# Two-layer trunk: gated linear attention, dilated attention, convolutional gated feed-forward, RMS norms

A Trainium2 kernel in Tile, and a series of changes to it. Each change is traced through the code, then its result is given.

The kernel runs 256 tokens of width 2048 through a gated linear attention layer and a dilated attention layer, each followed by a feed-forward block, and keeps the residual transposed in `hT` until the last feed-forward block copies it to `htok`. `Weights` streams the weight matrices listed in `order`, in that order: the sync queue loads `raw` tiles, and ScalarE and VectorE split them into F32R pairs `wh` and `wl`. `proj_t` and `proj_n` multiply these pairs with split activations from `xpool`, accumulate in PSUM tiles of `acc`, and hand the sums to an `evac` function. `Tasks` interleaves norms, gates, scores and softmax with the weight stream, since each `W.get` runs the tasks that are due. Tile orders accesses through tile dependencies and tag slots, and `keep_in_program_order` pins the opening phase.

## The inputs

The reference program's inputs, by name, type and shape:

~~~text
x: float32 [1, 256, 2048]
attn_norm: float32 [2, 2048]
gla_w_in: float32 [1, 2048, 6160]
gla_w_a2: float32 [1, 16, 1024]
gla_b_a2: float32 [1, 1024]
gla_head_norm: float32 [1, 512]
gla_w_out: float32 [1, 2048, 2048]
kv_norm: float32 [2048]
w_kv: float32 [2048, 4096]
dsa_w_q: float32 [1, 2048, 6144]
dsa_w_out: float32 [1, 2048, 2048]
ffn_norm: float32 [2, 2048]
ffn_w_up: float32 [2, 2048, 11264]
ffn_conv_w: float32 [2, 3, 5632]
ffn_conv_b: float32 [2, 5632]
ffn_w_down: float32 [2, 5632, 2048]
final_norm: float32 [2048]
~~~

## The kernel

This version passes the check below.

~~~python
import itertools
from contextlib import ExitStack
import concourse.bass as bass
from concourse import mybir
from concourse.masks import make_identity
from concourse._compat import with_exitstack
F32 = mybir.dt.float32
F32R = mybir.dt.float32r
AF = mybir.ActivationFunctionType
ALU = mybir.AluOpType
AX = mybir.AxisListType
PSUM = bass.MemoryType.PSUM
P = 128
D = 2048
KT = D // P
T = 256
DEPTH = 2
GH = 4
GK = 1024
GV = 2048
DK = GK // GH
DV = GV // GH
RANK = 16
GNORM = 16.0
CH = 64
AH = 16
HD = 128
NBR = 3
DILATIONS = (1, 4, 16)
KEYS_BACK = 128
DFF = 5632
FFT = DFF // P
EPS = 1e-6
NEG = -1.0e30
C2 = 2
LOOK = 5
DOWN_GROUPS = ((0, 3), (3, 6), (6, 9), (9, 11))
G_ATT0, G_FFN0, G_KV, G_ATT1, G_FFN1, G_HN, G_CONV = 0, 16, 32, 48, 64, 80, 84
PK_COLS = G_CONV + 2 * 4 * FFT
def slopes():
    import numpy as np
    start = 2.0 ** (-8.0 / AH)
    return [float(np.float32(start ** (i + 1))) for i in range(AH)]
class Tasks:
    def __init__(self):
        self.now = 0
        self.seq = 0
        self.todo = []
    def later(self, chunks, fn):
        self.seq += 1
        self.todo.append((self.now + chunks, self.seq, fn))
    def tick(self):
        while True:
            due = sorted(t for t in self.todo if t[0] <= self.now)
            if not due:
                break
            self.todo.remove(due[0])
            due[0][2]()
        self.now += 1
class Weights:
    def __init__(self, tc, pool, order, tasks):
        self.tc = tc
        self.nc = tc.nc
        self.pool = pool
        self.order = order
        self.tasks = tasks
        self.ready = []
        self.raw = []
        self.used = 0
    def load(self):
        i = len(self.raw)
        key, src, r0, c0 = self.order[i]
        v = src[r0 : r0 + 2 * C2 * P, c0 : c0 + 512].rearrange("(k p) n -> p k n", p=P)
        if i % 2 == 0:
            self.pair = self.pool.tile([P, 2 * C2, 512], F32, tag="raw", name=f"raw{i}", bufs=3)
        t = self.pair
        if i == 0:
            for k in range(C2):
                self.nc.sync.dma_start(t[:, k, :], v[:, k, :])
        elif i < 4:
            k = C2 * (i % 2)
            v = src[r0 : r0 + C2 * P, c0 : c0 + 512].rearrange("(k p) n -> p k n", p=P)
            self.nc.sync.dma_start(t[:, k : k + C2, :], v)
        else:
            self.nc.sync.dma_start(t, v)
            self.raw.append(t[:, :C2, :])
            self.raw.append(t[:, C2:, :])
            return
        self.raw.append(t[:, C2 * (i % 2) : C2 * (i % 2) + C2, :])
    def split(self):
        i = len(self.ready)
        raw = self.raw[i]
        wh = self.pool.tile([P, C2, 512], F32R, tag="wh", name=f"wh{i}", bufs=4)
        wl = self.pool.tile([P, C2, 512], F32R, tag="wl", name=f"wl{i}", bufs=4)
        if i < KT // C2:
            keep = self.tc.keep_in_program_order
            for k in range(C2):
                for n in self.operand(C2 * i + k):
                    keep(n)
                keep(self.nc.scalar.activation(wh[:, k, :], raw[:, k, :], AF.Copy))
                keep(self.nc.vector.tensor_sub(
                    wl[:, k, :], raw[:, k, :], wh[:, k, :].bitcast(F32)
                ))
            keep(self.keep_x(C2 * i))
        else:
            a = self.nc.scalar.activation(wh, raw, AF.Copy)
            v = self.nc.vector.tensor_sub(wl, raw, wh.bitcast(F32))
            if i < KT // C2 + 4:
                self.tc.keep_in_program_order(a)
                self.tc.keep_in_program_order(v)
        self.raw[i] = None
        self.ready.append((wh, wl))
    def between(self, n):
        self.transposes(n + 1)
        if n + 1 < KT // C2:
            self.split()
    def get(self, key):
        self.tasks.tick()
        assert self.order[self.used][0] == key, (self.order[self.used][0], key)
        n = self.used
        if n == 0:
            self.transposes(0)
        while len(self.raw) < min(n + LOOK, len(self.order)):
            self.load()
        while len(self.ready) < min(n + (1 if n < KT // C2 - 1 else 3), len(self.order)):
            self.split()
        w = self.ready[n]
        self.ready[n] = None
        self.used += 1
        return w
@with_exitstack
def trunk_kernel(ctx, tc, x, pk, w_a, wa2b, w_in, w_gout, w_kv, w_q, w_aout, w_up, w_down,
                 fnorm, tri_in, dist_in, out):
    nc = tc.nc
    S = ctx.enter_context
    const = S(tc.tile_pool(name="const", bufs=1))
    small = S(tc.tile_pool(name="small", bufs=2))
    xpool = S(tc.tile_pool(name="xpool", bufs=32))
    wpool = S(tc.tile_pool(name="wpool", bufs=4))
    acc = S(tc.tile_pool(name="acc", bufs=6, space=PSUM))
    misc = S(tc.tile_pool(name="misc", bufs=2, space=PSUM))
    order = []
    def plan(key, src, r0, nkt, c0):
        for k in range(0, nkt, C2):
            order.append(((key, c0, r0 + k * P), src, r0 + k * P, c0))
    for j in range(2):
        plan("in", w_in, 0, KT, GK + 512 * j)
    for j in range(4):
        plan("in", w_in, 0, KT, 2 * GK + 512 * j)
    for j in range(2):
        plan("in", w_in, 0, KT, 512 * j)
    for j in range(4):
        plan("in", w_in, 0, KT, 2 * GK + GV + 512 * j)
    out_parts = [(j, 0, KT) for j in range(4)]
    late_parts = [(0, 0, 12), (1, 0, 12), (0, 12, KT), (1, 12, KT), (2, 0, KT), (3, 0, KT)]
    for j, k0, k1 in out_parts:
        plan("gout", w_gout, k0 * P, k1 - k0, 512 * j)
    def plan_ffn(l):
        for g0, g1 in DOWN_GROUPS:
            for i in range(g0, g1):
                plan(f"up{l}", w_up[l], 0, KT, DFF + 512 * i)
                plan(f"up{l}", w_up[l], 0, KT, 512 * i)
            for j in range(4):
                plan(f"down{l}", w_down[l], 512 * g0, 4 * (g1 - g0), 512 * j)
    plan_ffn(0)
    for j in range(8):
        plan("kv", w_kv, 0, KT, 512 * j)
    for j in range(4):
        for b in range(NBR):
            plan("q", w_q, 0, KT, D * b + 512 * j)
    for j, k0, k1 in late_parts:
        plan("aout", w_aout, k0 * P, k1 - k0, 512 * j)
    plan_ffn(1)
    tasks = Tasks()
    later = tasks.later
    W = Weights(tc, wpool, order, tasks)
    ident = const.tile([P, P], F32, name="ident")
    make_identity(nc, ident)
    pks = const.tile([P, PK_COLS], F32, name="pks")
    nc.scalar.dma_start(pks[:, :G_CONV], pk[:, :G_CONV])
    ones = const.tile([P, P], F32, name="ones")
    nc.vector.memset(ones, 1.0)
    epsc = const.tile([P, 1], F32, name="epsc")
    nc.vector.memset(epsc, EPS)
    warm = const.tile([P, 1], F32, name="warm")
    nc.scalar.activation(warm, epsc, AF.Sqrt)
    pw = misc.tile([P, 512], F32, tag="m", name="pw")
    def warm_up(n):
        for _ in range(n):
            tc.keep_in_program_order(
                nc.tensor.matmul(pw[:, :P], ones, ones, start=True, stop=True)
            )
    warm_up(5)
    hT = const.tile([P, KT, T], F32, name="hT")
    def newton_rsqrt(dst, ss, n, inv, name):
        v = small.tile([P, n], F32, tag=f"nv{n}", name=name + "v")
        s = small.tile([P, n], F32, tag=f"ns{n}", name=name + "s")
        nc.scalar.activation(s, ss, AF.Sqrt, bias=epsc, scale=inv)
        nc.vector.tensor_scalar(v, ss, inv, EPS, ALU.mult, ALU.add)
        nc.vector.reciprocal(dst, s)
        if n == 1:
            nc.vector.scalar_tensor_tensor(s, dst, v, dst, ALU.mult, ALU.mult)
        else:
            nc.vector.tensor_mul(s, dst, dst)
            nc.vector.tensor_mul(s, s, v)
        nc.vector.tensor_scalar(s, s, -0.5, 1.5, ALU.mult, ALU.add)
        nc.vector.tensor_mul(dst, dst, s)
    class Norm:
        def __init__(self, name):
            self.name = name
            self.acc = None
            self.rb = self.rt = None
        def add(self, k):
            sq = small.tile([P, 2, T], F32, tag="sq", name=f"{self.name}sq{k}", bufs=2)
            nc.scalar.activation(sq, hT[:, k : k + 2, :], AF.Square)
            if self.acc is None:
                self.acc = sq
            else:
                nc.vector.tensor_add(self.acc, self.acc, sq)
        def sums(self):
            ps = misc.tile([P, 512], F32, tag="m", name=self.name + "ps")
            for h in range(2):
                for a in range(2):
                    nc.tensor.matmul(
                        ps[:, h : h + 1], self.acc[:, a, h * P : (h + 1) * P], ones[:, 0:1],
                        start=(a == 0), stop=(a == 1),
                    )
            self.root(ps[:, :2])
        def root(self, ss):
            self.rt = small.tile([P, 2], F32, tag="rt", name=self.name + "rt")
            newton_rsqrt(self.rt, ss, 2, 1.0 / D, self.name)
            self.dg = []
            for h in range(2):
                dg = small.tile([P, P], F32, tag="dg", name=f"{self.name}dg{h}", bufs=2)
                nc.vector.tensor_scalar(dg, ident, self.rt[:, h : h + 1], None, ALU.mult)
                self.dg.append(dg)
        def spread(self):
            pb = misc.tile([P, 512], F32, tag="m", name=self.name + "pb")
            for h in range(2):
                nc.tensor.matmul(
                    pb[:, h * P : (h + 1) * P], ones, self.dg[h], start=True, stop=True
                )
            self.rb = small.tile([P, T], F32, tag="rb", name=self.name + "rb")
            nc.scalar.activation(self.rb, pb[:, :T], AF.Copy)
        def schedule(self):
            later(1, self.sums)
            later(3, self.spread)
    def split_scaled(dst, src, gain):
        a = nc.scalar.activation(dst[:, 0, :], src, AF.Copy, scale=gain)
        v = nc.vector.scalar_tensor_tensor(
            dst[:, 1, :], src, gain, dst[:, 0, :].bitcast(F32), ALU.mult, ALU.subtract
        )
        return a, v
    def make_x(k, goff, name):
        t = xpool.tile([P, 2, T], F32R, tag="x", name=f"{name}{k}")
        split_scaled(t, hT[:, k, :], pks[:, goff + k : goff + k + 1])
        return t
    def proj_t(key, xs, c0, r0, evac, first=False, k0=0, k1=None):
        k1 = len(xs) if k1 is None else k1
        ps = [acc.tile([P, 512], F32, tag="a", name=f"pt_{key}_{c0}_{r0}_{i}") for i in range(4)]
        for k in range(k0, k1, C2):
            wh, wl = W.get((key, c0, r0 + (k - k0) * P))
            for i, kk in itertools.product(range(4), range(C2)) if not first else [
                (i, kk) for kk in range(C2) for i in range(4)
            ]:
                if first and (i, kk) == (0, 1):
                    W.between(k // C2)
                xk = xs[k + kk]
                st, sp = k + kk == k0, k + kk == k1 - 1
                cs = slice(i * P, (i + 1) * P)
                pin = tc.keep_in_program_order if first else lambda n: n
                pin(nc.tensor.matmul(
                    ps[i], wh[:, kk, cs], xk.rearrange("p a t -> p (a t)"), start=st, stop=False
                ))
                pin(nc.tensor.matmul(
                    ps[i][:, T:], wl[:, kk, cs], xk[:, 0, :], start=False, stop=sp
                ))
        for i in range(4):
            evac(i, ps[i][:, :T], ps[i][:, T:])
    def proj_last(key, xs, c0, r0, evac):
        nkt = len(xs)
        ws = [W.get((key, c0, r0 + k * P)) for k in range(0, nkt, C2)]
        for h, n0, n1 in ((0, 0, 512), (1, 0, 256), (1, 256, 512)):
            ps = acc.tile([P, 512], F32, tag="a", name=f"pl_{key}_{c0}_{r0}_{h}_{n0}")
            pv = ps[:, : n1 - n0]
            hs = slice(h * P, (h + 1) * P)
            for k in range(nkt):
                wh, wl = ws[k // C2]
                wh, wl = wh[:, k % C2, n0:n1], wl[:, k % C2, n0:n1]
                nc.tensor.matmul(pv, xs[k][:, 0, hs], wh, start=(k == 0), stop=False)
                nc.tensor.matmul(pv, xs[k][:, 0, hs], wl, start=False, stop=False)
                nc.tensor.matmul(pv, xs[k][:, 1, hs], wh, start=False, stop=(k == nkt - 1))
            evac(h, pv, n0, n1)
    def proj_n(key, xs, c0, r0, evac):
        nkt = len(xs)
        ps = [acc.tile([P, 512], F32, tag="a", name=f"pn_{key}_{c0}_{r0}_{i}") for i in range(2)]
        for k in range(0, nkt, C2):
            wh, wl = W.get((key, c0, r0 + k * P))
            for h in range(2):
                for kk in range(C2):
                    xk = xs[k + kk]
                    st, sp = k + kk == 0, k + kk == nkt - 1
                    hs = slice(h * P, (h + 1) * P)
                    nc.tensor.matmul(ps[h], xk[:, 0, hs], wh[:, kk, :], start=st, stop=False)
                    nc.tensor.matmul(ps[h], xk[:, 0, hs], wl[:, kk, :], start=False, stop=False)
                    nc.tensor.matmul(ps[h], xk[:, 1, hs], wh[:, kk, :], start=False, stop=sp)
        for h in range(2):
            evac(h, ps[h])
    def combine(pool, hi, lo, scale, dst, name, bufs=3):
        t = pool.tile([P, T], F32, tag="cmb", name=name, bufs=bufs)
        nc.scalar.activation(t, lo, AF.Copy)
        nc.vector.tensor_add(t, t, hi)
        nc.vector.tensor_mul(dst, t, scale)
    def residual(j, i, hi, lo):
        b = 4 * j + i
        nc.vector.tensor_add(hT[:, b, :], hT[:, b, :], hi)
        nc.vector.tensor_add(hT[:, b, :], hT[:, b, :], lo)
    def gla():
        g = ExitStack()
        pool = g.enter_context(tc.tile_pool(name="gla", bufs=1))
        xtok = pool.tile([P, 2, D], F32, tag="xv", name="xtok")
        xv = x.rearrange("(h p) d -> p h d", p=P)
        ssx = pool.tile([P, 2, 4], F32, name="ssx")
        norm = Norm("n0")
        xs = [None] * KT
        def load_x(k):
            nc.sync.dma_start(xtok[:, :, k * P : (k + 2) * P], xv[:, :, k * P : (k + 2) * P])
        for n in range(4):
            load_x(2 * n)
            W.load()
        load_x(8)
        load_x(10)
        W.load()
        load_x(12)
        load_x(14)
        keep = tc.keep_in_program_order
        xps = {}
        def transpose_x(k):
            ps = (misc if k % 4 == 0 else acc).tile(
                [P, 512], F32, tag="m" if k % 4 == 0 else "a", name=f"xt{k}"
            )
            for kk in range(2):
                for h in range(2):
                    keep(nc.tensor.transpose(
                        ps[:, kk * T + h * P : kk * T + (h + 1) * P],
                        xtok[:, h, (k + kk) * P : (k + kk + 1) * P],
                        ident,
                    ))
            xps[k] = ps
        def transposes(n):
            if n == 0:
                transpose_x(0)
                warm_up(3)
            else:
                for k in (2, 4) if n == 1 else (2 * n + 2,):
                    if k < KT:
                        transpose_x(k)
        def operand(k):
            xs[k] = xpool.tile([P, 2, T], F32R, tag="x", name=f"x0_{k}")
            ps = xps[k - k % 2][:, (k % 2) * T : (k % 2 + 1) * T]
            return split_scaled(xs[k], ps, pks[:, G_ATT0 + k : G_ATT0 + k + 1])
        def keep_x(k):
            return nc.scalar.activation(
                hT[:, k : k + 2, :].rearrange("p k t -> p (k t)"), xps[k], AF.Copy
            )
        W.transposes, W.operand, W.keep_x = transposes, operand, keep_x
        def squares(k):
            for h in range(2):
                sq = small.tile([P, 512], F32, tag="sq", name=f"xsq{k}{h}", bufs=2)
                keep(nc.scalar.activation(
                    sq, xtok[:, h, k * P : (k + 4) * P], AF.Square,
                    accum_out=ssx[:, h, k // 4 : k // 4 + 1],
                ))
        wa = pool.tile([P, KT, RANK], F32, name="wa")
        wa2 = []
        tri = pool.tile([P, P], F32, name="tri")
        kT = pool.tile([P, 8, T], F32, name="kT")
        eT = pool.tile([P, 8, T], F32, name="eT")
        el = pool.tile([P, 8, 4], F32, name="el")
        a_tok = pool.tile([P, 2, RANK], F32, name="a_tok")
        aT = pool.tile([RANK + 1, T], F32, name="aT")
        st = {}
        ls = {}
        e2 = {}
        def load_consts():
            nc.gpsimd.dma_start(wa, w_a)
            for c in range(2):
                t = pool.tile([P, 512], F32, tag="t2", name=f"wa2{c}", bufs=8)
                nc.gpsimd.dma_start(t[: RANK + 1, :], wa2b[:, c * 512 : (c + 1) * 512])
                wa2.append(t)
            nc.gpsimd.dma_start(tri, tri_in)
            nc.gpsimd.dma_start(pks[:, G_CONV:], pk[:, G_CONV:])
        def gain_a():
            nc.vector.tensor_mul(
                wa, wa, pks[:, G_ATT0 : G_ATT0 + KT].unsqueeze(2).to_broadcast([P, KT, RANK])
            )
            nc.vector.memset(aT, 1.0)
        def stats():
            sst = small.tile([P, 2], F32, tag="sst", name="sst0")
            for h in range(2):
                nc.vector.reduce_sum(sst[:, h : h + 1], ssx[:, h, :], axis=AX.X)
            norm.root(sst)
        def gate_a(h, q):
            if h == 0 and q == 0:
                st["pa"] = misc.tile([P, 512], F32, tag="m", name="pa")
            for k in range(4 * q, 4 * q + 4):
                nc.tensor.matmul(
                    st["pa"][:, 64 * h : 64 * h + RANK],
                    hT[:, k, h * P : (h + 1) * P],
                    wa[:, k, :],
                    start=(k == 0),
                    stop=(k == KT - 1),
                )
            if q == 3:
                nc.vector.tensor_scalar(
                    a_tok[:, h, :], st["pa"][:, 64 * h : 64 * h + RANK], norm.rt[:, h : h + 1],
                    None, ALU.mult,
                )
        def gate_t():
            pat = misc.tile([P, 512], F32, tag="m", name="pat")
            for h in range(2):
                nc.tensor.transpose(pat[:RANK, h * P : (h + 1) * P], a_tok[:, h, :], ident)
            nc.vector.tensor_copy(aT[:RANK, :], pat[:RANK, :T])
        def gate_z(c):
            for h in range(2):
                pz = misc.tile([P, 512], F32, tag="m", name=f"pz{h}{c}")
                nc.tensor.matmul(
                    pz, aT[:, h * P : (h + 1) * P], wa2[c][: RANK + 1, :],
                    start=True, stop=True,
                )
                t = pool.tile([P, 512], F32, tag="t2", name=f"ab{h}{c}", bufs=8)
                z = pool.tile([P, 512], F32, tag="t2", name=f"ls{h}{c}", bufs=8)
                nc.scalar.activation(t, pz, AF.Abs)
                nc.vector.tensor_scalar(z, pz, 0.0, None, ALU.min)
                ls[h, c] = z, t
        def gate_exp():
            for z, t in ls.values():
                keep(nc.scalar.activation(t, t, AF.Exp, scale=-1.0))
        def gate_ln():
            for z, t in ls.values():
                keep(nc.scalar.activation(t, t, AF.Ln, bias=ones[:, 0:1]))
                nc.vector.tensor_sub(z, z, t)
        def decay(jp):
            pc = misc.tile([P, 512], F32, tag="m", name=f"cum{jp}")
            for jj in range(2):
                c, o = divmod((2 * jp + jj) * P, 512)
                for h in range(2):
                    nc.tensor.matmul(
                        pc[:, jj * T + h * P : jj * T + (h + 1) * P],
                        ls[h, c][0][:, o : o + P], tri, start=True, stop=True,
                    )
            nc.scalar.activation(
                eT[:, 2 * jp : 2 * jp + 2, :].rearrange("p j t -> p (j t)"), pc, AF.Exp
            )
            t = pool.tile([P, 512], F32, tag="t2", name=f"e2{jp}", bufs=8)
            nc.scalar.activation(t, pc, AF.Exp, scale=-1.0)
            nc.vector.tensor_copy(
                el[:, 2 * jp : 2 * jp + 2, :], eT[:, 2 * jp : 2 * jp + 2, CH - 1 :: CH]
            )
            v = kT[:, 2 * jp : 2 * jp + 2, :].rearrange("p j t -> p (j t)")
            nc.vector.tensor_mul(v, v, t)
        later(5, load_consts)
        for n in range(4):
            later(8 + n, lambda n=n: squares(4 * n))
        later(13, stats)
        later(13, gain_a)
        later(15, norm.spread)
        for n in range(8):
            later(14 + n, lambda n=n: gate_a(n // 4, n % 4))
        later(22, gate_t)
        later(24, lambda: gate_z(0))
        later(25, lambda: gate_z(1))
        later(27, gate_exp)
        later(29, gate_ln)
        for jp in range(4):
            later(32 + 2 * jp, lambda jp=jp: decay(jp))
        def k_evac(j):
            def f(i, hi, lo):
                b = 4 * j + i
                nc.scalar.activation(kT[:, b, :], lo, AF.Copy)
                nc.vector.tensor_add(kT[:, b, :], kT[:, b, :], hi)
                later(10 if j == 0 else 5, lambda: nc.vector.tensor_mul(kT[:, b, :], kT[:, b, :], norm.rb))
            return f
        proj_t("in", xs, GK, 0, k_evac(0), first=True)
        proj_t("in", xs, GK + 512, 0, k_evac(1))
        V = pool.tile([P, 2, GV], F32, tag="xv", name="V")
        for j in range(4):
            def v_evac(h, ps, j=j):
                nc.scalar.activation(
                    V[:, h, 512 * j : 512 * (j + 1)], ps, AF.Copy, scale=norm.rt[:, h : h + 1]
                )
            proj_n("in", xs, 2 * GK + 512 * j, 0, v_evac)
        def q_evac(j):
            def f(i, hi, lo):
                b = 4 * j + i
                t = pool.tile([P, T], F32, tag="cmb", name=f"qc{b}", bufs=3)
                nc.scalar.activation(t, lo, AF.Copy)
                nc.vector.tensor_add(t, t, hi)
                nc.vector.scalar_tensor_tensor(t, t, DK ** -0.5, norm.rb, ALU.mult, ALU.mult)
                nc.vector.tensor_mul(eT[:, b, :], eT[:, b, :], t)
            return f
        sT = {}
        keys = {}
        def scores(hd):
            js = slice(2 * hd, 2 * hd + 2)
            kv = kT[:, js, :]
            def elb(n, w):
                return el[:, js, n : n + 1].to_broadcast([P, 2, w])
            e0 = pool.tile([P, 2, CH], F32, tag="dk1", name=f"e0_{hd}")
            e1 = pool.tile([P, 2, P], F32, tag="dk2", name=f"e1_{hd}")
            e2_ = pool.tile([P, 2, CH], F32, tag="dk3", name=f"e2_{hd}")
            q2 = pool.tile([P, 2, P], F32, tag="dk4", name=f"q2_{hd}")
            nc.vector.tensor_mul(e0, kv[:, :, 0:CH], elb(0, CH))
            nc.vector.tensor_mul(e1[:, :, :CH], e0, elb(1, CH))
            nc.vector.tensor_mul(e1[:, :, CH:], kv[:, :, CH : 2 * CH], elb(1, CH))
            nc.vector.tensor_mul(e2_, kv[:, :, 2 * CH : 3 * CH], elb(2, CH))
            nc.vector.tensor_copy(q2[:, :, :CH], eT[:, js, 2 * CH : 3 * CH])
            nc.vector.tensor_mul(q2[:, :, CH:], eT[:, js, 3 * CH :], elb(2, CH))
            keys[hd] = e0, e1, e2_, q2
        def scores_mm(hd):
            e0, e1, e2_, q2 = keys.pop(hd)
            js = slice(2 * hd, 2 * hd + 2)
            ps = misc.tile([P, 512], F32, tag="m", name=f"sc{hd}")
            k, q = kT[:, js, :], eT[:, js, :]
            parts = [
                (P, 0, k[:, :, :P], q[:, :, :P]),
                (CH, CH, e0, q[:, :, CH : 2 * CH]),
                (P, P, e1, q2),
                (P, 2 * P, k[:, :, P:], q[:, :, P:]),
                (CH, 2 * P + CH, e2_, q[:, :, 3 * CH :]),
            ]
            for rows, off, lh, rh in parts:
                n = rh.shape[2]
                for a in range(2):
                    nc.tensor.matmul(
                        ps[:rows, off : off + n], lh[:, a, :], rh[:, a, :],
                        start=(a == 0), stop=(a == 1),
                    )
            s = kT[:, js, :].rearrange("p j t -> p (j t)")[:, :384]
            nc.scalar.activation(s, ps[:, :384], AF.Copy)
            nc.gpsimd.affine_select(
                out=s[:, :T], in_=s[:, :T], pattern=[[1, T]], compare_op=ALU.is_ge,
                fill=0.0, base=0, channel_multiplier=-1,
            )
            nc.gpsimd.affine_select(
                out=s[:, T:], in_=s[:, T:], pattern=[[1, P]], compare_op=ALU.is_ge,
                fill=0.0, base=0, channel_multiplier=-1,
            )
            sT[hd] = s
        for j in range(2):
            proj_t("in", xs, 512 * j, 0, q_evac(j))
            for n in range(2):
                later(3 + 3 * n, lambda hd=2 * j + n: scores(hd))
                later(5 + 3 * n, lambda hd=2 * j + n: scores_mm(hd))
        os_ = [None] * KT
        heads = {}
        def head_o(hd):
            vs = slice(DV * hd, DV * (hd + 1))
            s = sT[hd]
            ss = small.tile([P, 2], F32, tag="hss", name=f"hss{hd}")
            ons = []
            for h in range(2):
                po = misc.tile([P, 512], F32, tag="m", name=f"o{hd}{h}")
                if h == 0:
                    nc.tensor.matmul(po, s[:, 0:P], V[:, 0, vs], start=True, stop=True)
                else:
                    nc.tensor.matmul(po, s[:, P:T], V[:, 0, vs], start=True, stop=False)
                    nc.tensor.matmul(po, s[:, T:], V[:, 1, vs], start=False, stop=True)
                on = pool.tile([P, 512], F32, tag="t2", name=f"on{hd}{h}", bufs=8)
                sq = small.tile([P, 512], F32, tag="sq", name=f"hsq{hd}{h}", bufs=2)
                nc.scalar.activation(on, po, AF.Copy)
                nc.scalar.activation(sq, on, AF.Square, accum_out=ss[:, h : h + 1])
                ons.append(on)
            rh = small.tile([P, 2], F32, tag="hrs", name=f"hrs{hd}")
            newton_rsqrt(rh, ss, 2, 1.0 / DV, f"hn{hd}")
            heads[hd] = ons, rh
        def head_t(hd, c2):
            ons, rh = heads[hd]
            pt = misc.tile([P, 512], F32, tag="m", name=f"ot{hd}{c2}")
            for cc in range(2):
                c = 2 * c2 + cc
                for h in range(2):
                    nc.tensor.transpose(
                        pt[:, cc * T + h * P : cc * T + (h + 1) * P],
                        ons[h][:, c * P : (c + 1) * P], ident,
                    )
            for cc in range(2):
                c = 2 * c2 + cc
                t = xpool.tile([P, 2, T], F32R, tag="x", name=f"go{hd}{c}")
                split_scaled(t, pt[:, cc * T : (cc + 1) * T], pks[:, G_HN + c : G_HN + c + 1])
                os_[4 * hd + c] = t
        for hd in range(GH):
            def r_evac(h, ps, hd=hd):
                ons, rh = heads[hd]
                t = pool.tile([P, 512], F32, tag="t2", name=f"gate{hd}{h}", bufs=8)
                nc.scalar.activation(t, ps, AF.Silu, scale=norm.rt[:, h : h + 1])
                nc.vector.scalar_tensor_tensor(
                    ons[h], ons[h], rh[:, h : h + 1], t, ALU.mult, ALU.mult
                )
            later(2, lambda hd=hd: head_o(hd))
            proj_n("in", xs, 2 * GK + GV + 512 * hd, 0, r_evac)
            later(2, lambda hd=hd: head_t(hd, 0))
            later(3, lambda hd=hd: head_t(hd, 1))
        phase.append(g)
        return os_
    def out_proj(key, os_, nrm, goff, xname, parts):
        norm = Norm(nrm)
        xs = []
        for j, k0, k1 in parts:
            def f(i, hi, lo, j=j, k1=k1):
                residual(j, i, hi, lo)
                if k1 == KT:
                    xs.append(make_x(4 * j + i, goff, xname))
                    if i % 2 == 1:
                        norm.add(4 * j + i - 1)
            proj_t(key, os_, 512 * j, k0 * P, f, k0=k0, k1=k1)
        norm.schedule()
        if phase:
            phase.pop().close()
        return norm, xs
    def ffn(l, norm, xs, last):
        f = ExitStack()
        pool = f.enter_context(tc.tile_pool(name=f"ffn{l}", bufs=1))
        cw = [G_CONV + (l * 4 + n) * FFT for n in range(4)]
        if last:
            htok = pool.tile([P, 2, D], F32, name="htok")
            fn = pool.tile([P, D], F32, name="fn")
            nc.gpsimd.dma_start(fn, fnorm.partition_broadcast(P))
            def to_tok(k, h):
                pt = misc.tile([P, 512], F32, tag="m", name=f"ht{k}{h}")
                for kk in range(4):
                    nc.tensor.transpose(
                        pt[:, kk * P : (kk + 1) * P], hT[:, k + kk, h * P : (h + 1) * P], ident
                    )
                nc.scalar.activation(htok[:, h, k * P : (k + 4) * P], pt, AF.Copy)
            for n in range(8):
                later(5 + 2 * n, lambda n=n: to_tok(4 * (n // 2), n % 2))
            ssf = pool.tile([P, 2, 5], F32, name="ssf")
            ov = out.rearrange("(h p) d -> p h d", p=P)
            def finish(h, n):
                sst = pool.tile([P, 1], F32, name=f"sst{h}")
                rf = pool.tile([P, 1], F32, name=f"rf{h}")
                nc.vector.reduce_sum(sst, ssf[:, h, :n], axis=AX.X)
                newton_rsqrt(rf, sst, 1, 1.0 / D, f"fin{h}")
                for j in range(4):
                    hv = htok[:, h, 512 * j : 512 * (j + 1)]
                    if j % 2 == 0:
                        nc.vector.tensor_scalar(hv, hv, rf, None, ALU.mult)
                    else:
                        nc.scalar.activation(hv, hv, AF.Copy, scale=rf)
                    nc.sync.dma_start(ov[:, h, 512 * j : 512 * (j + 1)], hv)
            nxt = None
            nxs = None
        else:
            nxt = Norm(f"nn{l}")
            nxs = []
        for gi, (g0, g1) in enumerate(DOWN_GROUPS):
            acts = []
            for i in range(g0, g1):
                ges = []
                def g_evac(ii, hi, lo, i=i, ges=ges):
                    ff = 4 * i + ii
                    gp = pool.tile([P, T + 2], F32, tag="gp", name=f"gp{l}_{ff}", bufs=4)
                    nc.gpsimd.memset(gp[:, 0:2], 0.0)
                    combine(pool, hi, lo, norm.rb, gp[:, 2:], f"gc{l}_{ff}", bufs=4)
                    c = pool.tile([P, T], F32, tag="ge", name=f"ge{l}_{ff}", bufs=10)
                    w = [pks[:, o + ff : o + ff + 1] for o in cw]
                    def conv():
                        nc.vector.tensor_scalar(c, gp[:, 2:], w[2], w[3], ALU.mult, ALU.add)
                        nc.vector.scalar_tensor_tensor(c, gp[:, 1 : T + 1], w[1], c, ALU.mult, ALU.add)
                        nc.vector.scalar_tensor_tensor(c, gp[:, 0:T], w[0], c, ALU.mult, ALU.add)
                        nc.scalar.activation(c, c, AF.Gelu)
                        nc.vector.tensor_mul(c, c, norm.rb)
                    later(1 + ii, conv)
                    ges.append(c)
                def u_evac(ii, hi, lo, i=i, ges=ges):
                    ff = 4 * i + ii
                    t = pool.tile([P, T], F32, tag="cmb", name=f"uc{l}_{ff}", bufs=4)
                    nc.scalar.activation(t, lo, AF.Copy)
                    nc.vector.tensor_add(t, t, hi)
                    nc.vector.tensor_mul(t, t, ges[ii])
                    a = xpool.tile([P, 2, T], F32R, tag="x", name=f"act{l}_{ff}")
                    nc.scalar.activation(a[:, 0, :], t, AF.Copy)
                    nc.vector.tensor_sub(a[:, 1, :], t, a[:, 0, :].bitcast(F32))
                    acts.append(a)
                proj_t(f"up{l}", xs, DFF + 512 * i, 0, g_evac)
                proj_t(f"up{l}", xs, 512 * i, 0, u_evac)
            final = gi == len(DOWN_GROUPS) - 1
            if final and last:
                later(4, lambda: nc.scalar.activation(warm, epsc, AF.Sqrt))
            for j in range(4):
                if not last:
                    def d_evac(i, hi, lo, j=j):
                        residual(j, i, hi, lo)
                        if final:
                            b = 4 * j + i
                            nxs.append(make_x(b, G_KV, "xkv"))
                            if i % 2 == 1:
                                nxt.add(b - 1)
                    proj_t(f"down{l}", acts, 512 * j, 512 * g0, d_evac)
                else:
                    def t_evac(h, ps, n0=0, n1=512, j=j):
                        c0, c1 = 512 * j + n0, 512 * j + n1
                        hv = htok[:, h, c0:c1]
                        nc.vector.tensor_add(hv, hv, ps)
                        if final:
                            n = j + (n0 > 0)
                            junk = small.tile([P, 512], F32, tag="sq", name=f"fj{h}{n}", bufs=2)
                            nc.scalar.activation(
                                junk[:, : c1 - c0], hv, AF.Square, accum_out=ssf[:, h, n : n + 1]
                            )
                            nc.vector.tensor_mul(hv, hv, fn[:, c0:c1])
                            if c1 == D:
                                finish(h, n + 1)
                    if final and j == 3:
                        proj_last(f"down{l}", acts, 512 * j, 512 * g0, t_evac)
                    else:
                        proj_n(f"down{l}", acts, 512 * j, 512 * g0, t_evac)
        if nxt is not None:
            nxt.schedule()
        f.close()
        return nxt, nxs
    def attention(norm, xkv):
        a = ExitStack()
        pool = a.enter_context(tc.tile_pool(name="att", bufs=1))
        sl = slopes()
        dist = pool.tile([P, NBR, T], F32, name="dist")
        nc.gpsimd.dma_start(dist, dist_in)
        rbs = pool.tile([P, T], F32, name="rbs")
        later(5, lambda: nc.vector.tensor_scalar(rbs, norm.rb, HD ** -0.5, None, ALU.mult))
        KTt = pool.tile([P, AH, T], F32, name="KTt")
        V = pool.tile([P, 2, D], F32, name="Vt")
        for j in range(4):
            def k_evac(i, hi, lo, j=j):
                combine(pool, hi, lo, norm.rb, KTt[:, 4 * j + i, :], f"akc{j}{i}", bufs=2)
            proj_t("kv", xkv, 512 * j, 0, k_evac)
        for j in range(4):
            def v_evac(h, ps, j=j):
                nc.scalar.activation(
                    V[:, h, 512 * j : 512 * (j + 1)], ps, AF.Copy, scale=norm.rt[:, h : h + 1]
                )
            proj_n("kv", xkv, D + 512 * j, 0, v_evac)
        xq = [make_x(k, G_ATT1, "xq") for k in range(KT)]
        os_ = [None] * KT
        S_ = {}
        mx = {}
        Q = {}
        def score(hd, b):
            if b == 0:
                S_[hd] = [
                    pool.tile([P, NBR, P * (h + 1)], F32, tag=f"s{h}", name=f"s{hd}{h}", bufs=4)
                    for h in range(2)
                ]
                mx[hd] = small.tile([P, 2, 2], F32, tag="mx", name=f"mx{hd}", bufs=6)
            q = Q.pop((hd, b))
            ps = misc.tile([P, 512], F32, tag="m", name=f"qk{hd}{b}")
            nc.tensor.matmul(ps[:, :P], q[:, :P], KTt[:, hd, :P], start=True, stop=True)
            nc.tensor.matmul(ps[:, P : P + T], q[:, P:], KTt[:, hd, :], start=True, stop=True)
            for h, o in ((0, 0), (1, P)):
                n = P * (h + 1)
                nc.vector.scalar_tensor_tensor(
                    S_[hd][h][:, b, :], dist[:, b, T - n :], sl[hd], ps[:, o : o + n],
                    ALU.mult, ALU.add,
                )
            if b == 1:
                for h in range(2):
                    nc.vector.reduce_max(
                        mx[hd][:, h, 0:1], S_[hd][h][:, 0:2, :].rearrange("p b n -> p (b n)"), axis=AX.X
                    )
        def softmax(hd):
            m = mx.pop(hd)
            l = small.tile([P, 2], F32, tag="l1", name=f"l{hd}", bufs=6)
            for h in range(2):
                nc.vector.reduce_max(m[:, h, 1:2], S_[hd][h][:, 2, :], axis=AX.X)
            nc.vector.tensor_tensor(m[:, :, 0], m[:, :, 0], m[:, :, 1], ALU.max)
            nc.vector.tensor_scalar(m[:, :, 0], m[:, :, 0], -1.0, None, ALU.mult)
            for h in range(2):
                sf = S_[hd][h].rearrange("p b n -> p (b n)")
                nc.scalar.activation(sf, sf, AF.Exp, bias=m[:, h, 0:1], accum_out=l[:, h : h + 1])
            nc.vector.reciprocal(l, l)
            for h in range(2):
                s = S_[hd][h]
                nc.vector.tensor_add(s[:, 0, :], s[:, 0, :], s[:, 1, :])
                nc.vector.tensor_add(s[:, 0, :], s[:, 0, :], s[:, 2, :])
                nc.vector.tensor_scalar(s[:, 0, :], s[:, 0, :], l[:, h : h + 1], None, ALU.mult)
        def weigh_t(hd):
            s0, s1 = S_[hd]
            pt = misc.tile([P, 512], F32, tag="m", name=f"pT{hd}")
            nc.tensor.transpose(pt[:, 0:P], s0[:, 0, :], ident)
            nc.tensor.transpose(pt[:, P:T], s1[:, 0, 0:P], ident)
            nc.tensor.transpose(pt[:, T : T + P], s1[:, 0, P:], ident)
            pT = s1.rearrange("p b n -> p (b n)")[:, T : T + 384]
            nc.scalar.activation(pT, pt[:, :384], AF.Copy)
        def weigh(hd):
            s1 = S_.pop(hd)[1]
            pT = s1.rearrange("p b n -> p (b n)")[:, T : T + 384]
            po = misc.tile([P, 512], F32, tag="m", name=f"ao{hd}")
            vs = slice(hd * HD, (hd + 1) * HD)
            nc.tensor.matmul(po[:, :T], V[:, 0, vs], pT[:, :T], start=True, stop=False)
            nc.tensor.matmul(po[:, P:T], V[:, 1, vs], pT[:, T:], start=False, stop=True)
            t = xpool.tile([P, 2, T], F32R, tag="x", name=f"ao_x{hd}")
            nc.scalar.activation(t[:, 0, :], po[:, :T], AF.Copy)
            nc.vector.tensor_sub(t[:, 1, :], po[:, :T], t[:, 0, :].bitcast(F32))
            os_[hd] = t
        for j in range(4):
            for b in range(NBR):
                def q_evac(i, hi, lo, j=j, b=b):
                    q = pool.tile([P, T], F32, tag="q", name=f"q{j}{b}{i}", bufs=5)
                    combine(pool, hi, lo, rbs, q, f"aqc{j}{b}{i}", bufs=2)
                    Q[4 * j + i, b] = q
                proj_t("q", xq, D * b + 512 * j, 0, q_evac)
                for i in range(4):
                    hd = 4 * j + i
                    later(1 + i, lambda hd=hd, b=b: score(hd, b))
                    if b == NBR - 1:
                        later(1 + i, lambda hd=hd: softmax(hd))
                        later(4 + i, lambda hd=hd: weigh_t(hd))
                        later(5 + i, lambda hd=hd: weigh(hd))
        phase.append(a)
        return os_
    phase = []
    go = gla()
    n1, x1 = out_proj("gout", go, "n1", G_FFN0, "x1_", out_parts)
    n2, xkv = ffn(0, n1, x1, False)
    ao = attention(n2, xkv)
    n3, x3 = out_proj("aout", ao, "n3", G_FFN1, "x3_", late_parts)
    ffn(1, n3, x3, True)
def kernel(**inputs):
    import numpy as _np
    import concourse.bacc as _bacc
    import concourse.tile as _tile
    from concourse import mybir as _mybir
    from concourse.bass_utils import run_bass_kernel_spmd as _run
    a = {k: _np.asarray(v) for k, v in inputs.items()}
    def cols(v):
        return v.reshape(-1, P).T
    parts = [cols(a["attn_norm"][0]), cols(a["ffn_norm"][0]), cols(a["kv_norm"]),
             cols(a["attn_norm"][1]), cols(a["ffn_norm"][1]), cols(a["gla_head_norm"][0])]
    for l in range(DEPTH):
        for n in range(3):
            parts.append(cols(a["ffn_conv_w"][l, n]))
        parts.append(cols(a["ffn_conv_b"][l]))
    pk = _np.concatenate(parts, axis=1)
    w_in = a["gla_w_in"][0]
    w_a = w_in[:, 2 * GK + 2 * GV :].reshape(KT, P, RANK).transpose(1, 0, 2)
    wa2b = _np.concatenate([a["gla_w_a2"][0], a["gla_b_a2"]], axis=0)
    tri = _np.zeros((P, P), _np.float32)
    for s in range(P):
        for t in range(s, (s // CH + 1) * CH):
            tri[s, t] = 1.0 / GNORM
    dist = _np.full((P, NBR, T), NEG, _np.float32)
    for b, d in enumerate(DILATIONS):
        diff = (P + _np.arange(P))[:, None] - _np.arange(T)[None, :]
        ok = (diff >= 0) & (diff % d == 0) & (diff // d <= KEYS_BACK)
        dist[:, b, :][ok] = -diff[ok]
    given = [
        ("x", a["x"][0]), ("pk", pk), ("w_a", w_a), ("wa2b", wa2b), ("w_in", w_in),
        ("w_gout", a["gla_w_out"][0]), ("w_kv", a["w_kv"]), ("w_q", a["dsa_w_q"][0]),
        ("w_aout", a["dsa_w_out"][0]), ("w_up", a["ffn_w_up"]), ("w_down", a["ffn_w_down"]),
        ("fnorm", a["final_norm"]), ("tri", tri),
        ("dist", dist),
    ]
    nc = _bacc.Bacc("TRN2", target_bir_lowering=False, num_devices=1)
    arrays, args = {}, []
    for name, v in given:
        v = _np.ascontiguousarray(v)
        arrays[f"in_{name}_dram"] = v
        args.append(nc.dram_tensor(f"in_{name}_dram", v.shape, _mybir.dt.from_np(v.dtype),
                                   kind="ExternalInput").ap())
    args.append(nc.dram_tensor("out_0_dram", (T, D), F32, kind="ExternalOutput").ap())
    with _tile.TileContext(nc) as tc:
        trunk_kernel(tc, *args)
    r = _run(nc, [arrays], core_ids=[0])
    return r.results[0]["out_0_dram"].reshape(1, T, D)
~~~

## The check

Each version is built for the chip and then run in the instruction-level simulator with its race detector on. The run must end, and the outputs must be finite and agree with the reference within bounds. A version can fail by a data race (a PSUM bank conflict among them), a semaphore race, a deadlock, NaN or inf, wrong values, a read of memory that it has not written, or a refusal by the build. The simulator fills memory that was never written with NaN and refuses most reads of bytes that still belong to an earlier tile. Tile gives a tile its slot at its first write; tiles of one tag take their slots in the order in which the code first writes them, while other ready work may be reordered; a deadlock over slots is found when the kernel is built.

## Change 1, to the kernel above

~~~diff
--- before.py
+++ after.py
@@ -180,6 +180,8 @@
     nc.scalar.dma_start(pks[:, :G_CONV], pk[:, :G_CONV])
     ones = const.tile([P, P], F32, name="ones")
     nc.vector.memset(ones, 1.0)
+    ones_r = const.tile([P, P], F32R, name="ones_r")
+    nc.vector.tensor_copy(ones_r, ones)
     epsc = const.tile([P, 1], F32, name="epsc")
     nc.vector.memset(epsc, EPS)
     warm = const.tile([P, 1], F32, name="warm")
@@ -190,11 +192,12 @@
             tc.keep_in_program_order(
                 nc.tensor.matmul(pw[:, :P], ones, ones, start=True, stop=True)
             )
-    warm_up(5)
+    warm_up(7)
     hT = const.tile([P, KT, T], F32, name="hT")
     def newton_rsqrt(dst, ss, n, inv, name):
-        v = small.tile([P, n], F32, tag=f"nv{n}", name=name + "v")
-        s = small.tile([P, n], F32, tag=f"ns{n}", name=name + "s")
+        bufs = 2 if n < T else 1
+        v = small.tile([P, n], F32, tag=f"nv{n}", name=name + "v", bufs=bufs)
+        s = small.tile([P, n], F32, tag=f"ns{n}", name=name + "s", bufs=bufs)
         nc.scalar.activation(s, ss, AF.Sqrt, bias=epsc, scale=inv)
         nc.vector.tensor_scalar(v, ss, inv, EPS, ALU.mult, ALU.add)
         nc.vector.reciprocal(dst, s)
@@ -242,9 +245,29 @@
                 )
             self.rb = small.tile([P, T], F32, tag="rb", name=self.name + "rb")
             nc.scalar.activation(self.rb, pb[:, :T], AF.Copy)
-        def schedule(self):
-            later(1, self.sums)
-            later(3, self.spread)
+        def sums_wide(self):
+            nc.vector.tensor_add(self.acc[:, 0, :], self.acc[:, 0, :], self.acc[:, 1, :])
+            t = small.tile([P, 2, T], F32R, tag="sq", name=self.name + "sp", bufs=2)
+            nc.scalar.activation(t[:, 0, :], self.acc[:, 0, :], AF.Copy)
+            nc.vector.tensor_sub(t[:, 1, :], self.acc[:, 0, :], t[:, 0, :].bitcast(F32))
+            self.parts = t
+        def roots_wide(self):
+            ps = misc.tile([P, 512], F32, tag="m", name=self.name + "pw")
+            nc.tensor.matmul(
+                ps, ones_r, self.parts.rearrange("p a t -> p (a t)"), start=True, stop=True
+            )
+            ss = small.tile([P, T], F32, tag="ssw", name=self.name + "ss", bufs=1)
+            self.rb = small.tile([P, T], F32, tag="rb", name=self.name + "rb")
+            nc.scalar.activation(ss, ps[:, T:], AF.Copy)
+            nc.vector.tensor_add(ss, ss, ps[:, :T])
+            newton_rsqrt(self.rb, ss, T, 1.0 / D, self.name)
+        def schedule(self, wide):
+            if wide:
+                later(1, self.sums_wide)
+                later(3, self.roots_wide)
+            else:
+                later(1, self.sums)
+                later(3, self.spread)
     def split_scaled(dst, src, gain):
         a = nc.scalar.activation(dst[:, 0, :], src, AF.Copy, scale=gain)
         v = nc.vector.scalar_tensor_tensor(
@@ -260,21 +283,29 @@
         ps = [acc.tile([P, 512], F32, tag="a", name=f"pt_{key}_{c0}_{r0}_{i}") for i in range(4)]
         for k in range(k0, k1, C2):
             wh, wl = W.get((key, c0, r0 + (k - k0) * P))
-            for i, kk in itertools.product(range(4), range(C2)) if not first else [
-                (i, kk) for kk in range(C2) for i in range(4)
-            ]:
-                if first and (i, kk) == (0, 1):
-                    W.between(k // C2)
-                xk = xs[k + kk]
-                st, sp = k + kk == k0, k + kk == k1 - 1
-                cs = slice(i * P, (i + 1) * P)
-                pin = tc.keep_in_program_order if first else lambda n: n
+            pin = tc.keep_in_program_order if first else lambda n: n
+            def high(i, kk):
                 pin(nc.tensor.matmul(
-                    ps[i], wh[:, kk, cs], xk.rearrange("p a t -> p (a t)"), start=st, stop=False
+                    ps[i], wh[:, kk, i * P : (i + 1) * P],
+                    xs[k + kk].rearrange("p a t -> p (a t)"), start=k + kk == k0, stop=False,
                 ))
+            def low(i, kk):
                 pin(nc.tensor.matmul(
-                    ps[i][:, T:], wl[:, kk, cs], xk[:, 0, :], start=False, stop=sp
+                    ps[i][:, T:], wl[:, kk, i * P : (i + 1) * P], xs[k + kk][:, 0, :],
+                    start=False, stop=k + kk == k1 - 1,
                 ))
+            if first:
+                for kk in range(C2):
+                    for i in range(4):
+                        if (i, kk) == (0, 1):
+                            W.between(k // C2)
+                        high(i, kk)
+                        low(i, kk)
+            else:
+                for i in range(4):
+                    for part in (high, low):
+                        for kk in range(C2):
+                            part(i, kk)
         for i in range(4):
             evac(i, ps[i][:, :T], ps[i][:, T:])
     def proj_last(key, xs, c0, r0, evac):
@@ -350,7 +381,7 @@
         def transposes(n):
             if n == 0:
                 transpose_x(0)
-                warm_up(3)
+                warm_up(9)
             else:
                 for k in (2, 4) if n == 1 else (2 * n + 2,):
                     if k < KT:
@@ -614,7 +645,7 @@
                     if i % 2 == 1:
                         norm.add(4 * j + i - 1)
             proj_t(key, os_, 512 * j, k0 * P, f, k0=k0, k1=k1)
-        norm.schedule()
+        norm.schedule(wide=True)
         if phase:
             phase.pop().close()
         return norm, xs
@@ -717,7 +748,7 @@
                     else:
                         proj_n(f"down{l}", acts, 512 * j, 512 * g0, t_evac)
         if nxt is not None:
-            nxt.schedule()
+            nxt.schedule(wide=False)
         f.close()
         return nxt, nxs
     def attention(norm, xkv):
~~~

The change adds a `ones_r` copy, a wide norm path for `out_proj` with new `nv256`, `ns256` and `ssw` tiles, regrouped matmuls in `proj_t`, and longer warm-ups. Two things are to be checked: whether every pool open at once, `att` included, still fits in SBUF beside the added tiles, and whether the two `sq` slots suffice for `self.acc` and `self.parts` through `roots_wide`.

Pool `att` holds, in bytes per partition, `dist` 3072, `rbs` 1024, `KTt` 16384, `Vt` 16384, two `cmb` 2048, four `s0` 6144, four `s1` 12288 and five `q` 5120, which is 62464. Open beside it are `xpool` with 32 x 2048 = 65536, `wpool` with 24576 + 16384 + 16384 = 57344, `const` with 19160 before the diff, and `small`, whose `sq`, `rb` and `dg` alone take 7168. The diff adds 512 for `ones_r` and 1024 each for `nv256`, `ns256` and `ssw`, all in pools that stay open. That makes 152792, and 215256 with `att`. The Trainium skill's page "SBUF — State Buffer" gives about 208 KiB usable, about 212,800 bytes, so the pools overrun it by more than 2000.

`self.acc` keeps one `sq` slot from the first `add`. Each later square passes through the other slot and dies at its `tensor_add`. `self.parts` then takes that other slot until the matmul in `roots_wide`, and `ss` has its own tag. Two live tiles meet two slots, so this place holds, and the build stops where `att` is allocated.

Verdict: the build refuses it.

Result: the version was refused by the build.

~~~text
ValueError: Not enough space for pool "att" with 61 kb per partition, max_allocated=0 in MemoryType.SB. There was 57.6875 kb per partition left
  Pool allocated at kernel.py:756
  line 903, in kernel: trunk_kernel(tc, *args)
~~~

## Change 2, to the kernel above

~~~diff
--- before.py
+++ after.py
@@ -178,8 +178,9 @@
     make_identity(nc, ident)
     pks = const.tile([P, PK_COLS], F32, name="pks")
     nc.scalar.dma_start(pks[:, :G_CONV], pk[:, :G_CONV])
-    ones = const.tile([P, P], F32, name="ones")
-    nc.vector.memset(ones, 1.0)
+    ones_r = const.tile([P, P], F32R, name="ones")
+    ones = ones_r.bitcast(F32)
+    nc.vector.memset(ones_r, 1.0)
     epsc = const.tile([P, 1], F32, name="epsc")
     nc.vector.memset(epsc, EPS)
     warm = const.tile([P, 1], F32, name="warm")
~~~

The change declares the `ones` tile as F32R under the handle `ones_r`, fills it by a memset on that handle, and makes `ones` an F32 bitcast of it. Two things are to be checked: whether every user of `ones` reads 1.0 through the F32 view and is ordered after the fill, and whether `nc.vector.memset` may legally write an F32R destination.

`ones` and `ones_r` name the same 512 bytes per partition. `warm_up` reads `ones` as both matmul operands, `sums` reads `ones[:, 0:1]`, `spread` reads `ones`, and `gate_ln` takes `bias=ones[:, 0:1]`. All of them are traced after the fill. The bitcast changes the dtype of the view and not the tile, so Tile's tracking of that tile orders the fill before each reader. The readers' side holds.

The fill is `nc.vector.memset(ones_r, 1.0)`, and its access pattern carries F32R. The kernel's other F32R tiles, `wh`, `wl` and the `x` tiles, are written by `nc.scalar.activation`, `tensor_sub` or `scalar_tensor_tensor`. Its other memsets, on `epsc`, `aT` and `gp`, have F32 destinations. MEMSET cannot write float32r: the destination dtype is part of the instruction, and the ISA does not admit this one for a fill. The bits of 1.0 would be the same under either dtype, but the rule is on the dtype that the access pattern names. No legal instruction exists for this call, so the build is refused there, before `epsc` is filled.

Verdict: the build refuses it.

Result: the version was refused by the build.

~~~text
AssertionError: memset: ap has dtype dt.float32r, which MEMSET cannot write (the compiler back end fails NEFF generation with NCC_IXCG864, an ISA check); memset a float32 bitcast of the access pattern instead, ap.bitcast(dt.float32), which fills it with the constant's float32 bits (a float32r matmul truncates the low 12 mantissa bits of whatever the tile holds)
  line 873, in kernel: trunk_kernel(tc, *args)
  line 183, in trunk_kernel: nc.vector.memset(ones_r, 1.0)
~~~

## Change 3, to the kernel above

~~~diff
--- before.py
+++ after.py
@@ -178,7 +178,8 @@
     make_identity(nc, ident)
     pks = const.tile([P, PK_COLS], F32, name="pks")
     nc.scalar.dma_start(pks[:, :G_CONV], pk[:, :G_CONV])
-    ones = const.tile([P, P], F32, name="ones")
+    ones_r = const.tile([P, P], F32R, name="ones")
+    ones = ones_r.bitcast(F32)
     nc.vector.memset(ones, 1.0)
     epsc = const.tile([P, 1], F32, name="epsc")
     nc.vector.memset(epsc, EPS)
@@ -242,9 +243,29 @@
                 )
             self.rb = small.tile([P, T], F32, tag="rb", name=self.name + "rb")
             nc.scalar.activation(self.rb, pb[:, :T], AF.Copy)
-        def schedule(self):
-            later(1, self.sums)
-            later(3, self.spread)
+        def sums_wide(self):
+            nc.vector.tensor_add(self.acc[:, 0, :], self.acc[:, 0, :], self.acc[:, 1, :])
+            t = small.tile([P, 2, T], F32R, tag="sq", name=self.name + "sp", bufs=2)
+            nc.scalar.activation(t[:, 0, :], self.acc[:, 0, :], AF.Copy)
+            nc.vector.tensor_sub(t[:, 1, :], self.acc[:, 0, :], t[:, 0, :].bitcast(F32))
+            self.parts = t
+        def roots_wide(self):
+            ps = misc.tile([P, 512], F32, tag="m", name=self.name + "pw")
+            nc.tensor.matmul(
+                ps, ones_r, self.parts.rearrange("p a t -> p (a t)"), start=True, stop=True
+            )
+            ss = self.acc[:, 0, :]
+            self.rb = small.tile([P, T], F32, tag="rb", name=self.name + "rb")
+            nc.scalar.activation(ss, ps[:, T:], AF.Copy)
+            nc.vector.tensor_add(ss, ss, ps[:, :T])
+            newton_rsqrt(self.rb, ss, T, 1.0 / D, self.name)
+        def schedule(self, wide):
+            if wide:
+                later(1, self.sums_wide)
+                later(3, self.roots_wide)
+            else:
+                later(1, self.sums)
+                later(3, self.spread)
     def split_scaled(dst, src, gain):
         a = nc.scalar.activation(dst[:, 0, :], src, AF.Copy, scale=gain)
         v = nc.vector.scalar_tensor_tensor(
@@ -260,21 +281,29 @@
         ps = [acc.tile([P, 512], F32, tag="a", name=f"pt_{key}_{c0}_{r0}_{i}") for i in range(4)]
         for k in range(k0, k1, C2):
             wh, wl = W.get((key, c0, r0 + (k - k0) * P))
-            for i, kk in itertools.product(range(4), range(C2)) if not first else [
-                (i, kk) for kk in range(C2) for i in range(4)
-            ]:
-                if first and (i, kk) == (0, 1):
-                    W.between(k // C2)
-                xk = xs[k + kk]
-                st, sp = k + kk == k0, k + kk == k1 - 1
-                cs = slice(i * P, (i + 1) * P)
-                pin = tc.keep_in_program_order if first else lambda n: n
+            pin = tc.keep_in_program_order if first else lambda n: n
+            def high(i, kk):
                 pin(nc.tensor.matmul(
-                    ps[i], wh[:, kk, cs], xk.rearrange("p a t -> p (a t)"), start=st, stop=False
+                    ps[i], wh[:, kk, i * P : (i + 1) * P],
+                    xs[k + kk].rearrange("p a t -> p (a t)"), start=k + kk == k0, stop=False,
                 ))
+            def low(i, kk):
                 pin(nc.tensor.matmul(
-                    ps[i][:, T:], wl[:, kk, cs], xk[:, 0, :], start=False, stop=sp
+                    ps[i][:, T:], wl[:, kk, i * P : (i + 1) * P], xs[k + kk][:, 0, :],
+                    start=False, stop=k + kk == k1 - 1,
                 ))
+            if first:
+                for kk in range(C2):
+                    for i in range(4):
+                        if (i, kk) == (0, 1):
+                            W.between(k // C2)
+                        high(i, kk)
+                        low(i, kk)
+            else:
+                for i in range(4):
+                    for part in (high, low):
+                        for kk in range(C2):
+                            part(i, kk)
         for i in range(4):
             evac(i, ps[i][:, :T], ps[i][:, T:])
     def proj_last(key, xs, c0, r0, evac):
@@ -350,7 +379,7 @@
         def transposes(n):
             if n == 0:
                 transpose_x(0)
-                warm_up(3)
+                warm_up(9)
             else:
                 for k in (2, 4) if n == 1 else (2 * n + 2,):
                     if k < KT:
@@ -614,7 +643,7 @@
                     if i % 2 == 1:
                         norm.add(4 * j + i - 1)
             proj_t(key, os_, 512 * j, k0 * P, f, k0=k0, k1=k1)
-        norm.schedule()
+        norm.schedule(wide=True)
         if phase:
             phase.pop().close()
         return norm, xs
@@ -717,7 +746,7 @@
                     else:
                         proj_n(f"down{l}", acts, 512 * j, 512 * g0, t_evac)
         if nxt is not None:
-            nxt.schedule()
+            nxt.schedule(wide=False)
         f.close()
         return nxt, nxs
     def attention(norm, xkv):
~~~

The change makes `ones` an F32 view of an F32R tile, adds a wide norm path for `out_proj`, regroups the matmuls of `proj_t`, and lengthens one warm-up. Two things are to be checked: whether `ones_r`, filled through its F32 view, is a legal F32R operand in `roots_wide`, and whether the double-buffered `nv256` and `ns256` tiles fit in SBUF beside the `att` pool.

`ones_r` is declared F32R and `ones = ones_r.bitcast(F32)`, so `nc.vector.memset(ones, 1.0)` has an F32 destination and puts the word of 1.0 into all 128 columns. The mantissa of 1.0 is zero, so the same word read as F32R is 1.0 as well. In `roots_wide` both `ones_r` and `self.parts` are F32R, as both operands are in `proj_t`, and the fill is a write of the same tile, so it is ordered first. The operand is legal.

`newton_rsqrt` takes `tag=f"nv{n}"` and `tag=f"ns{n}"` from `small`, opened with `bufs=2`. The call with `T` makes n 256, so two new tags hold two tiles of 1024 bytes each: 4096 bytes in a pool open to the end. `xpool` has 65536, `wpool` 57344, `const` 19160, and `sq`, `rb` and `dg` 7168. With the new tags that is 153304. `att` needs 62464, of which `KTt` and `Vt` are 32768. The sum is 215768 against the about 208 KiB usable that the Trainium skill states in "SBUF — State Buffer". Pool `att` cannot be placed and the build refuses the kernel.

Verdict: the build refuses it.

Result: the version was refused by the build.

~~~text
ValueError: Not enough space for pool "att" with 61 kb per partition, max_allocated=0 in MemoryType.SB. There was 57.1875 kb per partition left
  Pool allocated at kernel.py:754
  line 901, in kernel: trunk_kernel(tc, *args)
~~~

## Change 4, to the kernel above

~~~diff
--- before.py
+++ after.py
@@ -260,21 +260,29 @@
         ps = [acc.tile([P, 512], F32, tag="a", name=f"pt_{key}_{c0}_{r0}_{i}") for i in range(4)]
         for k in range(k0, k1, C2):
             wh, wl = W.get((key, c0, r0 + (k - k0) * P))
-            for i, kk in itertools.product(range(4), range(C2)) if not first else [
-                (i, kk) for kk in range(C2) for i in range(4)
-            ]:
-                if first and (i, kk) == (0, 1):
-                    W.between(k // C2)
-                xk = xs[k + kk]
-                st, sp = k + kk == k0, k + kk == k1 - 1
-                cs = slice(i * P, (i + 1) * P)
-                pin = tc.keep_in_program_order if first else lambda n: n
+            pin = tc.keep_in_program_order if first else lambda n: n
+            def high(i, kk):
                 pin(nc.tensor.matmul(
-                    ps[i], wh[:, kk, cs], xk.rearrange("p a t -> p (a t)"), start=st, stop=False
+                    ps[i], wh[:, kk, i * P : (i + 1) * P],
+                    xs[k + kk].rearrange("p a t -> p (a t)"), start=k + kk == k0, stop=False,
                 ))
+            def low(i, kk):
                 pin(nc.tensor.matmul(
-                    ps[i][:, T:], wl[:, kk, cs], xk[:, 0, :], start=False, stop=sp
+                    ps[i][:, T:], wl[:, kk, i * P : (i + 1) * P], xs[k + kk][:, 0, :],
+                    start=False, stop=k + kk == k1 - 1,
                 ))
+            if first:
+                for kk in range(C2):
+                    for i in range(4):
+                        if (i, kk) == (0, 1):
+                            W.between(k // C2)
+                        high(i, kk)
+                        low(i, kk)
+            else:
+                for i in range(4):
+                    for part in (high, low):
+                        for kk in range(C2):
+                            part(i, kk)
         for i in range(4):
             evac(i, ps[i][:, :T], ps[i][:, T:])
     def proj_last(key, xs, c0, r0, evac):
~~~

The change splits the matmul pair in `proj_t` into `high` and `low`, and outside the `first` path issues both `high` matmuls of a block before its two `low` ones. Two things are to be checked: whether each `ps[i]` bank still starts once and accumulates every product before `evac`, and whether the `first` path keeps its pinned order around `W.between`.

Each `ps[i]` is a `[P, 512]` F32 tile, 2 KiB, a bank of its own. `start=k + kk == k0` is true once per bank, in `high(i, 0)` of the first block, and that matmul covers all 512 columns because the rearranged operand is 2 x 256 wide. Each `low` adds to columns from `T` up, already written by it. Within a block a bank receives high 0, high 1, low 0, low 1. They write one tile, so Tile keeps their order, and the Trainium skill's page "PSUM — Partial Sum Buffer" states that matmuls start and complete in program order. `stop` falls on the last `low`. For 16 k-tiles a bank takes 16 `high` and 16 `low` before `evac`, which stands after the loop and reads the same tile.

In the `first` path `kk` is the outer loop and `i` the inner one: four pinned pairs, `W.between(k // C2)` at `(0, 1)`, four pinned pairs. The replaced list gave this same sequence. `xs[k]` and `xs[k + 1]` are set by that block's `split`, run in `get` for block 0 and in the preceding `between` for the others. Both places hold.

Verdict: it passes the check.

Result: the version passed the check.

## Change 5, on top of change 4

~~~diff
--- before.py
+++ after.py
@@ -178,7 +178,8 @@
     make_identity(nc, ident)
     pks = const.tile([P, PK_COLS], F32, name="pks")
     nc.scalar.dma_start(pks[:, :G_CONV], pk[:, :G_CONV])
-    ones = const.tile([P, P], F32, name="ones")
+    ones_r = const.tile([P, P], F32R, name="ones")
+    ones = ones_r.bitcast(F32)
     nc.vector.memset(ones, 1.0)
     epsc = const.tile([P, 1], F32, name="epsc")
     nc.vector.memset(epsc, EPS)
@@ -190,11 +191,15 @@
             tc.keep_in_program_order(
                 nc.tensor.matmul(pw[:, :P], ones, ones, start=True, stop=True)
             )
-    warm_up(5)
+    warm_up(7)
     hT = const.tile([P, KT, T], F32, name="hT")
     def newton_rsqrt(dst, ss, n, inv, name):
-        v = small.tile([P, n], F32, tag=f"nv{n}", name=name + "v")
-        s = small.tile([P, n], F32, tag=f"ns{n}", name=name + "s")
+        if n == T:
+            vs = small.tile([P, 2, T], F32, tag="sq", name=name + "vs", bufs=2)
+            v, s = vs[:, 0, :], vs[:, 1, :]
+        else:
+            v = small.tile([P, n], F32, tag=f"nv{n}", name=name + "v")
+            s = small.tile([P, n], F32, tag=f"ns{n}", name=name + "s")
         nc.scalar.activation(s, ss, AF.Sqrt, bias=epsc, scale=inv)
         nc.vector.tensor_scalar(v, ss, inv, EPS, ALU.mult, ALU.add)
         nc.vector.reciprocal(dst, s)
@@ -242,9 +247,29 @@
                 )
             self.rb = small.tile([P, T], F32, tag="rb", name=self.name + "rb")
             nc.scalar.activation(self.rb, pb[:, :T], AF.Copy)
-        def schedule(self):
-            later(1, self.sums)
-            later(3, self.spread)
+        def sums_wide(self):
+            nc.vector.tensor_add(self.acc[:, 0, :], self.acc[:, 0, :], self.acc[:, 1, :])
+            t = small.tile([P, 2, T], F32R, tag="sq", name=self.name + "sp", bufs=2)
+            nc.scalar.activation(t[:, 0, :], self.acc[:, 0, :], AF.Copy)
+            nc.vector.tensor_sub(t[:, 1, :], self.acc[:, 0, :], t[:, 0, :].bitcast(F32))
+            self.parts = t
+        def roots_wide(self):
+            ps = misc.tile([P, 512], F32, tag="m", name=self.name + "pw")
+            nc.tensor.matmul(
+                ps, ones_r, self.parts.rearrange("p a t -> p (a t)"), start=True, stop=True
+            )
+            ss = self.acc[:, 0, :]
+            self.rb = small.tile([P, T], F32, tag="rb", name=self.name + "rb")
+            nc.scalar.activation(ss, ps[:, T:], AF.Copy)
+            nc.vector.tensor_add(ss, ss, ps[:, :T])
+            newton_rsqrt(self.rb, ss, T, 1.0 / D, self.name)
+        def schedule(self, wide):
+            if wide:
+                later(1, self.sums_wide)
+                later(3, self.roots_wide)
+            else:
+                later(1, self.sums)
+                later(3, self.spread)
     def split_scaled(dst, src, gain):
         a = nc.scalar.activation(dst[:, 0, :], src, AF.Copy, scale=gain)
         v = nc.vector.scalar_tensor_tensor(
@@ -358,7 +383,7 @@
         def transposes(n):
             if n == 0:
                 transpose_x(0)
-                warm_up(3)
+                warm_up(9)
             else:
                 for k in (2, 4) if n == 1 else (2 * n + 2,):
                     if k < KT:
@@ -622,7 +647,7 @@
                     if i % 2 == 1:
                         norm.add(4 * j + i - 1)
             proj_t(key, os_, 512 * j, k0 * P, f, k0=k0, k1=k1)
-        norm.schedule()
+        norm.schedule(wide=True)
         if phase:
             phase.pop().close()
         return norm, xs
@@ -725,7 +750,7 @@
                     else:
                         proj_n(f"down{l}", acts, 512 * j, 512 * g0, t_evac)
         if nxt is not None:
-            nxt.schedule()
+            nxt.schedule(wide=False)
         f.close()
         return nxt, nxs
     def attention(norm, xkv):
~~~

The change fills an F32R tile `ones_r` through its F32 view `ones`, adds a wide norm path whose scratch comes from `sq`, and lengthens the warm-ups. Two things are to be checked: whether `ones_r`, written only as F32, is a legal F32R operand for the matmul in `roots_wide`, and whether the two `sq` slots can serve `self.acc`, `self.parts` and `vs` in turn.

`nc.vector.memset(ones, 1.0)` goes through `ones = ones_r.bitcast(F32)`, so the fill has an F32 destination, which MEMSET can write. Both handles are views of one 512-byte tile, and Tile orders the fill before the matmul in `roots_wide`. There both operands are F32R, as in `proj_t`. The mantissa of 1.0 is zero, so the words mean 1.0 in either dtype, and each output column holds the sum over 128 partitions. The operand is legal.

`sq` has two slots of 2048 bytes. `self.acc` keeps one through eight `add` calls, while seven squares pass through the other. `self.parts` takes the second slot and is last read by the matmul. `ss = self.acc[:, 0, :]` stays in the first slot and is rewritten from `ps`. `vs` then needs the second slot at the `AF.Sqrt` activation, after the matmul that frees it, and the matmul waits for nothing of `vs`. The slots serve in turn, and no pool grows, since `vs` has the size of an `sq` tile. `roots_wide` runs at the fourth `get` of `ffn`, and `g_evac` first reads `norm.rb` after the eighth.

Verdict: it passes the check.

Result: the version passed the check.
